# A change to a kernel

A Trainium2 kernel in Tile. Each change is traced through the code before it is run; then its result is given, and at the end why.

## The inputs

From the reference program:

~~~python
D_MODEL = 1024
BATCH = 1
SEQ = 1024
DEPTH = 2
N_MIXERS = 2
EXPAND = 2
D_INNER = EXPAND * D_MODEL
RMS_EPS = 1e-6
GLA_HEADS = 4
GLA_DK = D_MODEL // 2
GLA_DV = D_INNER
GLA_HEAD_K = GLA_DK // GLA_HEADS
GLA_HEAD_V = GLA_DV // GLA_HEADS
GLA_GATE_RANK = 16
GLA_GATE_NORMALIZER = 16.0
GLA_CHUNK = 64
GLA_PROJ = 2 * GLA_DK + 2 * GLA_DV + GLA_GATE_RANK
SSD_HEAD_DIM = 64
SSD_HEADS = D_INNER // SSD_HEAD_DIM
SSD_GROUPS = 8
SSD_HEADS_PER_GROUP = SSD_HEADS // SSD_GROUPS
SSD_STATE = 128
SSD_CONV = 4
SSD_CHUNK = 64
SSD_CONV_DIM = D_INNER + 2 * SSD_GROUPS * SSD_STATE
SSD_PROJ = D_INNER + SSD_CONV_DIM + SSD_HEADS
N_GLA = (DEPTH + 1) // 2
N_SSD = DEPTH // 2
kernel_name = "hybrid_gla_mamba2_interleaved"
_drawn_inputs = setup_inputs
def setup_inputs(seed: int = 0) -> dict:
    key = jax.random.key(seed)
    ks = jax.random.split(key, 17)
    f32 = jnp.float32
    def normal(k, shape, scale):
        return jax.random.normal(k, shape, f32) * scale
    x = jax.random.normal(ks[0], (BATCH, SEQ, D_MODEL), f32)
    norm_w = 1.0 + normal(ks[1], (DEPTH, D_MODEL), 0.02)
    gla_in_proj = normal(ks[2], (N_GLA, D_MODEL, GLA_PROJ), D_MODEL ** -0.5)
    gla_gate_up = normal(ks[3], (N_GLA, GLA_GATE_RANK, GLA_DK), GLA_GATE_RANK ** -0.5)
    gla_gate_bias = normal(ks[4], (N_GLA, GLA_DK), 0.1)
    gla_head_norm = 1.0 + normal(ks[5], (N_GLA, GLA_HEAD_V), 0.02)
    gla_out_proj = normal(ks[6], (N_GLA, GLA_DV, D_MODEL), GLA_DV ** -0.5)
    ssd_in_proj = normal(ks[7], (N_SSD, D_MODEL, SSD_PROJ), D_MODEL ** -0.5)
    ssd_conv_w = normal(ks[8], (N_SSD, SSD_CONV, SSD_CONV_DIM), SSD_CONV ** -0.5)
    ssd_conv_b = normal(ks[9], (N_SSD, SSD_CONV_DIM), 0.02)
    dt0 = jnp.exp(jax.random.uniform(ks[10], (N_SSD, SSD_HEADS), f32, np.log(1e-3), np.log(1e-1)))
    ssd_dt_bias = dt0 + jnp.log(-jnp.expm1(-dt0))
    ssd_a_log = jnp.log(jax.random.uniform(ks[11], (N_SSD, SSD_HEADS), f32, 1.0, 16.0))
    ssd_d = 1.0 + normal(ks[12], (N_SSD, SSD_HEADS), 0.02)
    ssd_gate_norm = 1.0 + normal(ks[13], (N_SSD, D_INNER), 0.02)
    ssd_out_proj = normal(ks[14], (N_SSD, D_INNER, D_MODEL), D_INNER ** -0.5)
    final_norm = 1.0 + normal(ks[15], (D_MODEL,), 0.02)
    return {"x": x, "norm_w": norm_w,
            "gla_in_proj": gla_in_proj, "gla_gate_up": gla_gate_up, "gla_gate_bias": gla_gate_bias,
            "gla_head_norm": gla_head_norm, "gla_out_proj": gla_out_proj,
            "ssd_in_proj": ssd_in_proj, "ssd_conv_w": ssd_conv_w, "ssd_conv_b": ssd_conv_b,
            "ssd_dt_bias": ssd_dt_bias, "ssd_a_log": ssd_a_log, "ssd_d": ssd_d,
            "ssd_gate_norm": ssd_gate_norm, "ssd_out_proj": ssd_out_proj,
            "final_norm": final_norm}
def setup_inputs(seed=0):
    import zlib
    import numpy as np
    out = dict(_drawn_inputs(seed))
    spreads = {}
    factors = {'gla_head_norm': 4.342,
     'ssd_conv_b': 2.975,
     'ssd_d': 7.284,
     'ssd_gate_norm': 4.284,
     'final_norm': 2.861}
    for name, (base, spread) in spreads.items():
        noise = np.random.default_rng([zlib.crc32(name.encode()), seed]).standard_normal(out[name].shape)
        drawn = base * np.exp(spread * noise) if base else spread * noise
        out[name] = __import__('jax').numpy.asarray(drawn.astype(out[name].dtype))
    for name, factor in factors.items():
        out[name] = (out[name] * factor).astype(out[name].dtype)
    return out
~~~

## The kernel

This version passes the check below. Parts that the changes do not touch are left out, as marked.

~~~python
from contextlib import ExitStack
import numpy as np
import concourse.bass as bass
import concourse.tile as tile
from concourse import mybir
from concourse._compat import with_exitstack
from concourse.masks import make_identity
F32 = mybir.dt.float32
F32R = mybir.dt.float32r
U8 = mybir.dt.uint8
AF = mybir.ActivationFunctionType
ALU = mybir.AluOpType
P = 128
T = 512
NT = 2
D = 1024
KB = D // P
NC = T // P
EPS = 1e-6
NTMP = 8
LN_EXP, SILU = "natural_log_exp_and_others", "silu_and_others"
ORDER = mybir.DependencyInfo(mybir.DependencyClass.NoSync, mybir.DependencyReason.DATA)
GH = 4
DI = 2048
QUARTERS = {16: (0, 4), 4: (12, 16), 1: (60, 32)}
N_MASK = 60 + 3 * 32 + 128
N_RAW = 640
SG = 8
C_NORM = 0
C_FIN = C_NORM + 16
C_GB = C_FIN + 8
C_HN = C_GB + 4
C_CW = C_HN + 4
C_CB = C_CW + 128
C_GN = C_CB + 32
C_DS = C_GN + 16
C_DTB = C_DS + 16
C_AL = C_DTB + 1
N_PAR = C_AL + 1
@with_exitstack
def hybrid_kernel(ctx: ExitStack, tc: tile.TileContext, xT, w_in0, w_gk, w_up, w_out0,
                  w_in1, w_dt, w_out1, par, masks, tri, out):
    nc = tc.nc
    V, A, G, PE = nc.vector, nc.scalar, nc.gpsimd, nc.tensor
    dma = nc.sync.dma_start
    def pool(name, bufs, **k):
        return ctx.enter_context(tc.tile_pool(name=name, bufs=bufs, **k))
    cst = pool("cst", 1)
    sb = pool("sb", 1)
    psp = pool("psp", 4, space=bass.MemoryType.PSUM)
    psm = pool("psm", 4, space=bass.MemoryType.PSUM)
    dram = pool("dram", 1, space=bass.MemoryType.DRAM)
    cnt = [0]
    def tl(tag, bufs, shape=(P, T), dt=F32):
        cnt[0] += 1
        return sb.tile(list(shape), dt, name=f"{tag}_{cnt[0]}", tag=tag, bufs=bufs)
    def ps(tag):
        cnt[0] += 1
        return (psp if tag == "pp" else psm).tile([P, T], F32, name=f"{tag}_{cnt[0]}", tag=tag)
    def tmp(n=P):
        t = tl("t", NTMP)
        return t[:] if n == P else t[0:n, :]
    def c3(ap, w=P):
        return ap.rearrange("p (n w) -> p n w", w=w)
    table = [None, None, []]
    def act(out, in_, func, **k):
        name = SILU if func == AF.Silu else LN_EXP
        i = None
        if name != table[0]:
            i = A.preload_act_table_set(name)
            for m in table[2]:
                tc.add_manual_dep(i.ins, m.ins.name, ORDER, reason="table")
            table[:] = name, i, []
        o = A.activation(out, in_, func, **k)
        tc.add_manual_dep(o.ins, table[1].ins.name, ORDER, reason="table")
        table[2].append(o)
        return o
    pr = cst.tile([P, N_PAR], F32, name="pr")
    prn = cst.tile([P, C_FIN], F32, name="prn")
    A.dma_start(prn[:], par[:, 0:C_FIN])
    ident = cst.tile([P, P], F32, name="ident")
    make_identity(nc, ident)
    ones = cst.tile([P, P], F32, name="ones")
    G.memset(ones[:], 1.0)
    one = ones[:, 0:1]
    msk = cst.tile([P, N_MASK], U8, name="msk")
    trim = cst.tile([P, P], F32, name="trim")
    idd = cst.tile([64, 32], F32, name="idd")
    onr = cst.tile([P, P], F32R, name="onr")
    V.tensor_copy(onr[:], ones[:])
    ea_log = cst.tile([32, 1], F32, name="ea_log")
    warm = ps("mb")
    for _ in range(8):
        PE.matmul(warm[:, 0:P], ones[:], ones[:], start=True, stop=True)
    halo = cst.tile([P, 32, 3], F32, name="halo")
    heads = []
    a64 = cst.tile([P, NC, 64], F32, name="a64")
    at = cst.tile([P, NC, P], F32, name="at")
    def late_constants():
        dma(pr[:], par)
        mskf = tmp()
        dma(mskf[:, 0:N_MASK], masks)
        dma(trim[:], tri)
        G.memset(a64[:], 0.0)
        G.memset(at[:], 0.0)
        V.tensor_copy(msk[:], mskf[:, 0:N_MASK])
        V.tensor_tensor(idd[:], ident[0:64, 0:32], ident[0:64, 32:64], op=ALU.add)
        act(ea_log[:], pr[0:32, C_AL:C_AL + 1], AF.Exp)
    def col(c, n=P):
        return (prn if c < C_FIN else pr)[0:n, c:c + 1]
    x1 = [[dram.tile([P, T], F32, name=f"x1_{k}_{t}") for t in range(NT)] for k in range(KB)]
    S_carry = [dram.tile([P, T], F32, name=f"S_{h}") for h in range(GH)]
    a_cum = [dram.tile([32, T], F32, name=f"a_cum_{t}") for t in range(NT)]
    H_carry = [dram.tile([P, 256], F32, name=f"H_{g}") for g in range(SG)]
    y_spill = [[dram.tile([P, T], F32, name=f"y_{k}_{i}") for i in range(2)] for k in range(4)]
    def xsrc(layer, k, t):
        return x1[k][t][:] if layer else xT[k, :, t * T:(t + 1) * T]
    RAWS, SPLIT = 3, 4
    units = []
    raws, parts = {}, {}
    pend = []
    pos = [0]
    END = object()
    lows, unsaved = {}, {}
    def prefetch(i, ahead=RAWS):
        for n in range(len(parts), min(len(raws), i + SPLIT)):
            src, w, _, own, prep = (*units[n], None, None)[:5]
            if prep or src is None:
                parts[n] = prep() if prep else ()
                continue
            if own:
                hi, lo = own()
            else:
                hi, lo = tl("wh", 5, dt=F32R), tl("wl", 5, dt=F32R)
            A.copy(hi[:, 0:w], raws[n][:, 0:w])
            key = src[1]
            if key in lows:
                dma(lo[:, 0:w].bitcast(F32), lows[key][:])
            else:
                G.tensor_tensor(lo[:, 0:w], raws[n][:, 0:w], hi[:, 0:w].bitcast(F32), op=ALU.subtract)
                unsaved[n] = key, lo
            parts[n] = hi, lo
        for n in [n for n in unsaved if n < i + 2]:
            key, lo = unsaved.pop(n)
            lows[key] = dram.tile([P, T], F32, name="low_" + "_".join(map(str, key)))
            dma(lows[key][:], lo[:].bitcast(F32))
        for n in range(len(raws), min(len(units), len(parts) + ahead)):
            src, w = units[n][:2]
            raws[n] = None
            if src is not None:
                raws[n] = tl("wraw", RAWS)
                dma(raws[n][:, 0:w], src[0])
    def flush():
        while pend:
            pend.pop(0)()
    def run(n, sides):
        for _ in range(n):
            i = pos[0]
            prefetch(i)
            after = list(pend)
            pend.clear()
            units[i][2](*parts[i])
            for f in after:
                f()
            pos[0] += 1
            for s in list(sides):
                s[2] += s[1]
                while s[2] >= 1 and s in sides:
                    s[2] -= 1
                    if next(s[0], END) is END:
                        sides.remove(s)
    def drain(g):
        for _ in g:
            pass
    def piece(w, i, hf):
        return w[i][:, hf * T:(hf + 1) * T], (names[id(w)], i, hf)
    names = {id(w_in0): "in0", id(w_out0): "out0", id(w_in1): "in1", id(w_out1): "out1"}
    def mm3(o, lh, ll, rh, rl, first, last):
        m = PE.matmul(o, lh, rh, start=first, stop=False)
        PE.matmul(o, lh, rl, start=False, stop=False)
        return m, PE.matmul(o, ll, rh, start=False, stop=last)
    def rows_units(src, rh, rl, evac):
        box = []
        def half(hf):
            def f(wh, wl):
                if hf == 0:
                    box.append(ps("pp"))
                for k in range(4):
                    ks = slice(k * P, (k + 1) * P)
                    mm3(box[0][:], wh[:, ks], wl[:, ks], rh[4 * hf + k], rl[4 * hf + k],
                        hf == 0 and k == 0, hf == 1 and k == 3)
                if hf == 1:
                    pend.append(lambda: evac(box[0]))
            return f
        return [(piece(*src, hf), T, half(hf)) for hf in range(2)]
    def small_units(src, rh, rl, evac, again=None, bank="pp"):
        box, first = [], len(units)
        def half(hf):
            def prep():
                if hf == 0:
                    box.append(tl("w2", 1, (P, KB, 32)))
                    A.copy(box[0][:], c3(raws[first][:, 0:KB * 32], 32))
                rows = []
                for k in range(4 * hf, 4 * hf + 4):
                    rows.append(tmp())
                    if again:
                        again(k, rows[-1])
                        continue
                    (G if k % 2 else V).tensor_tensor(rows[-1], rh[k].bitcast(F32), rl[k].bitcast(F32), op=ALU.add)
                return rows
            def f(*rows):
                if hf == 0:
                    box.append(ps(bank))
                w, o = box
                for j in range(4):
                    PE.matmul(o[32 * j:32 * (j + 1), :], w[:, 4 * hf + j, :], rows[j], start=(hf == 0), stop=(hf == 1))
                if hf == 1:
                    def sums():
                        a = tmp(32)
                        A.copy(a, o[0:32, :])
                        for j in range(1, 4):
                            V.tensor_tensor(a, o[32 * j:32 * (j + 1), :], a, op=ALU.add)
                        evac(a)
                    pend.append(sums)
            return f, prep
        for hf in range(2):
            f, prep = half(hf)
            units.append((None if hf else (src, None), KB * 32, f, None, prep))
    def rstd_steps(ssum, n, box, var=None, stay=False):
        hi, lo = tl("t", NTMP, dt=F32R)[:], tl("t", NTMP, dt=F32R)[:]
        A.copy(hi, ssum)
        V.tensor_tensor(lo, ssum, hi.bitcast(F32), op=ALU.subtract)
        p = ps("mb")
        PE.matmul(p[:], onr[:], hi, start=True, stop=False)
        PE.matmul(p[:], onr[:], lo, start=False, stop=True)
        yield
        yield from rstd_of(p, n, box, var, stay)
    def rstd_of(p, n, box, var, stay=False):
        v = tmp() if var is None else var
        p = p if isinstance(p, bass.AP) else p[:]
        V.tensor_scalar(v, p, 1.0 / n, EPS, op0=ALU.mult, op1=ALU.add)
        r = p if stay else tl("rstd", 3)[:]
        l = tmp()
        act(l, v, AF.Ln)
        act(l, l, AF.Exp, scale=-0.5)
        newton(V, r, v, l)
        box.append(r)
        yield
    def newton(eng, r, v, l):
        m = tmp()[:, 0:v.shape[1]]
        eng.tensor_tensor(m, v, l, op=ALU.mult)
        eng.scalar_tensor_tensor(m, m, -0.5, l, op0=ALU.mult, op1=ALU.mult)
        eng.scalar_tensor_tensor(r, m, 1.5, l, op0=ALU.add, op1=ALU.mult)
    def square_into(ss, src, first, eng):
        if first:
            A.activation(ss, src, AF.Square)
        else:
            sq = tmp()
            A.activation(sq, src, AF.Square)
            eng.tensor_tensor(ss, ss, sq, op=ALU.add)
    def loader(layer, t):
        tiles = []
        def get(k):
            while len(tiles) < min(KB, k + 3):
                tiles.append(tl("xn", 3))
                dma(tiles[-1][:], xsrc(layer, len(tiles) - 1, t))
            return tiles[k][:]
        return get
    def norm_stats(layer, t, box):
        get = loader(layer, t)
        get(0)
        ss = tl("ss", 3)[:]
        for k in range(KB):
            x = get(k)
            square_into(ss, x, k == 0, V)
            yield
        yield from rstd_steps(ss, D, box)
    def norm_apply(layer, t, box, rh, rl):
        get = loader(layer, t)
        get(0)
        r = box[0]
        for k in range(KB):
            x = get(k)
            h = tmp()
            V.scalar_tensor_tensor(h, x, col(C_NORM + layer * KB + k), r, op0=ALU.mult, op1=ALU.mult)
            a = tl(f"hh{k}", 1, dt=F32R)[:]
            b = tl(f"hl{k}", 1, dt=F32R)[:]
            A.copy(a, h)
            V.tensor_tensor(b, h, a.bitcast(F32), op=ALU.subtract)
            rh.append(a)
            rl.append(b)
            if k % 2:
                yield
    accs, values = {}, []
    def raw_rows(rh, rl, r):
        ss = tl("ss", 3)[:]
        p = None
        def square(k):
            nonlocal p
            if k == 0:
                AP_.activation(ss, accs[0], AF.Square)
                return
            p = ps("mb")[:] if p is None else p
            AP_.activation(p, accs[k], AF.Square)
            V.tensor_tensor(ss, p, ss, op=ALU.add)
        for k in range(KB):
            x = accs[k]
            w = col(C_NORM + k)
            a = tl(f"hh{k}", 1, dt=F32R)[:]
            b = tl(f"hl{k}", 1, dt=F32R)[:]
            A.mul(a, x, w)
            V.scalar_tensor_tensor(b, x, w, a.bitcast(F32), op0=ALU.mult, op1=ALU.subtract)
            rh.append(a)
            rl.append(b)
            for i in ((), (), (0,), (1,), (2, 3), (4,), (5,), (6,))[k]:
                square(i)
            yield
        square(7)
        while not values:
            yield
        m = PE.matmul(p, ones[:], ss, start=True, stop=True)
        tc.add_manual_dep(m.ins, values[-1].ins.name, ORDER, reason="sum")
        drain(rstd_of(p, D, r, None))
        yield
        for c in range(NC):
            PE.matmul(p[:, c:c + 1], ss[:, c * P:(c + 1) * P], one, start=True, stop=True)
        rt = cst.tile([P, 3, NC], F32, name="rtok")
        V.tensor_scalar(rt[:, 0, :], p[:, 0:NC], 1.0 / D, EPS, op0=ALU.mult, op1=ALU.add)
        act(rt[:, 1, :], rt[:, 0, :], AF.Ln)
        act(rt[:, 1, :], rt[:, 1, :], AF.Exp, scale=-0.5)
        newton(V, rt[:, 2, :], rt[:, 0, :], rt[:, 1, :])
        r.append(rt[:, 2, :])
        yield
    class InOrder:
        def __init__(self, e):
            self.e = e
        def __getattr__(self, name):
            f = getattr(self.e, name)
            return lambda *a, **k: tc.keep_in_program_order(f(*a, **k))
    VP, AP_, GP = InOrder(V), InOrder(A), InOrder(G)
    def load_acc(t):
        for k in range(KB):
            accs[k] = tl(f"acc{k}", 1)[:]
            dma(accs[k], xsrc(0, k, t))
            yield
    class Gla:
        def __init__(self, t):
            self.t, self.raw, self.r = t, t == 0, []
            self.rh, self.rl = [], []
            self.q, self.k, self.v, self.g, self.y = {}, {}, {}, {}, {}
        def plain(self, dst, o):
            if self.raw:
                V.tensor_tensor(dst, o, self.r[0][0:dst.shape[0], :], op=ALU.mult)
            else:
                A.copy(dst, o)
        def gk(self):
            def evac(o):
                low = o
                if self.raw:
                    V.tensor_tensor(low, o, self.r[0][0:32, :], op=ALU.mult)
                st = tl("stp", 2, (P, T), F32R)
                G.memset(st[96:P, :].bitcast(F32), 0.0)
                V.tensor_copy(st[0:32, :], low)
                V.tensor_tensor(st[32:64, :], low, st[0:32, :].bitcast(F32), op=ALU.subtract)
                V.tensor_copy(st[64:96, :], low)
                self.low = st[:]
            small_units(w_gk, self.rh, self.rl, evac,
                        (lambda k, row: A.mul(row, accs[k], col(C_NORM + k))) if self.raw else None,
                        "mb" if self.raw else "pp")
        def qkv(self, h, parts="qkv"):
            base, rh, rl = h * 10, self.rh, self.rl
            if "q" in parts:
                self.qk(h)
            if "v" not in parts:
                return
            banks = []
            def vrow(kb):
                def f(wh, wl):
                    if kb == 0:
                        banks.extend(ps("pp") for _ in range(NC))
                    for c in range(NC):
                        cs = slice(c * P, (c + 1) * P)
                        o = banks[c][:]
                        PE.matmul(o, rh[kb][:, cs], wh[:], start=(kb == 0), stop=False)
                        PE.matmul(o, rh[kb][:, cs], wl[:], start=False, stop=False)
                        m = PE.matmul(o, rl[kb][:, cs], wh[:], start=False, stop=(kb == KB - 1))
                    if not values:
                        values.append(m)
                    if kb == KB - 1:
                        def evac():
                            self.v[h] = []
                            for c in range(NC):
                                vt = tl("v", 6)[:]
                                if self.raw:
                                    A.mul(vt, banks[c][:], self.r[1][:, c:c + 1])
                                elif c % 2:
                                    V.tensor_copy(vt, banks[c][:])
                                else:
                                    A.copy(vt, banks[c][:])
                                self.v[h].append(vt)
                        pend.append(evac)
                return f
            for kb in range(KB):
                units.append((piece(w_in0, base + 2 + kb // 2, kb % 2), T, vrow(kb)))
            if self.raw and h == 0:
                self.gk()
        def qk(self, h):
            base = h * 10
            rh, rl = self.rh, self.rl
            def eq(o):
                self.q[h] = tl("m0", 2)[:]
                if self.raw:
                    V.scalar_tensor_tensor(self.q[h], o[:], 128.0 ** -0.5, self.r[0], op0=ALU.mult, op1=ALU.mult)
                else:
                    A.mul(self.q[h], o[:], 128.0 ** -0.5)
            def ek(o):
                self.k[h] = tl("m1", 2)[:]
                self.plain(self.k[h], o[:])
            uq, uk = rows_units((w_in0, base), rh, rl, eq), rows_units((w_in0, base + 1), rh, rl, ek)
            if not (self.raw and h == 0):
                units.extend(uq + uk)
                if h == 0:
                    self.gk()
# ... lines 424 to 426 left out
        FIRST = [(0, 0), (0, 1), (0, 2), (1, 0), (2, 0), (1, 1), (2, 1), (1, 2), (2, 2), (3, 0), (3, 1), (3, 2)]
        def three(self, rows):
            banks, held = [], []
            def unit(hf):
                def f(wh, wl):
                    held.append((wh, wl))
                    if len(held) < 3:
                        return
                    if hf == 0:
                        banks.extend(ps("mb") for _ in rows)
                    steps = self.FIRST if hf == 0 else [(k, n) for k in range(4) for n in range(3)]
                    last = {n: max(i for i, (_, m) in enumerate(steps) if m == n) for n in range(3)}
                    order = [(i, *x, j) for i, x in enumerate(steps) for j in range(3)]
                    if hf == 0:
                        order[0:9] = sorted(order[0:9], key=lambda x: x[3])
                    for i, k, n, j in order:
                        w, r = held[n][j == 2], (self.rl if j == 1 else self.rh)[4 * hf + k]
                        PE.matmul(banks[n][:], w[:, k * P:(k + 1) * P], r, start=(hf == k == j == 0),
                                  stop=(hf == 1 and i == last[n] and j == 2))
                    held.clear()
                    if hf == 1:
                        pend.append(lambda: pend.append(lambda: [e(o) for (_, e), o in zip(rows, banks)]))
                return f
            for hf in range(2):
                for i, _ in rows:
                    units.append((piece(w_in0, i, hf), T, unit(hf)))
        def gate_row(self, h):
            def eg(o):
                g = tl("sg", 4)[:]
                self.plain(g, o[:])
                self.g[h].append(g)
            return eg
        def gate(self, h, n0=0, n1=4):
            if n0 == 0:
                self.g[h] = []
            for vb in range(n0, n1):
                units.extend(rows_units((w_in0, h * 10 + 6 + vb), self.rh, self.rl, self.gate_row(h)))
        def outp(self, h):
            t = self.t
            def unit(fb):
                def f(wh, wl):
                    yh, yl = self.y[h]
                    o = ps("pp")
                    for k in range(4):
                        ks = slice(k * P, (k + 1) * P)
                        mm3(o[:], wh[:, ks], wl[:, ks], yh[k], yl[k], k == 0, k == 3)
                    def evac():
                        V.tensor_tensor(accs[fb], o[:], accs[fb], op=ALU.add)
                        if h == GH - 1:
                            pend.append(lambda: dma(x1[fb][t][:], accs[fb]))
                    pend.append(evac)
                return f
            for fb in range(KB):
                i = (h // 2) * KB + fb
                units.append((piece(w_out0, i, h % 2), T, unit(fb)))
        def mixer(self, h):
            t = self.t
# ... lines 484 to 489 left out
            S = None
            if t:
                S = tl("x", 4)[:]
                dma(S, S_carry[h][:])
            yield
            z = ps("mb")
            PE.matmul(z[:], wup[:], self.low, start=True, stop=True)
            yield
            m, l = tmp(), tmp()
            A.activation(l, z[:], AF.Abs, bias=col(C_GB + h))
            V.tensor_scalar(m, z[:], col(C_GB + h), 0.0, op0=ALU.add, op1=ALU.min)
            act(l, l, AF.Exp, scale=-1.0)
            act(l, l, AF.Ln, bias=one)
            b = tl("m2", 1)[:]
            for c in range(NC):
                cs = slice(c * P, (c + 1) * P)
                V.tensor_tensor_scan(b[:, cs], m[:, cs], l[:, cs], 0.0, op0=ALU.add, op1=ALU.subtract)
            A.copy(z[:], b)
            bz, zc = z[:], c3(z[:])
# ... lines 509 to 529 left out
            def keys(s):
                e = tmp()
                bv = c3(b, s)
                V.tensor_tensor(c3(e, s), bv[:, :, s - 1:s].to_broadcast([P, T // s, s]), c3(bz, s), op=ALU.subtract)
                act(e, e, AF.Exp, scale=1.0 / 16)
                V.tensor_tensor(e, k, e, op=ALU.mult)
                return e
# ... lines 537 to 571 left out
            for c in range(NC):
                cs = slice(c * P, (c + 1) * P)
                PE.transpose(ptk[:, cs], kd[:, cs], ident[:])
            o2 = [tl(tag, 1, (P, 2, T))[:] for tag in ("o0", "o1")]
            flat = [x.rearrange("p n w -> p (n w)") for x in o2]
# ... lines 577 to 586 left out
            def split(c):
                if c < nst:
                    vh, vl = tl("t", NTMP, dt=F32R)[:], tl("t", NTMP, dt=F32R)[:]
                    A.copy(vh, v[c])
                    G.tensor_tensor(vl, v[c], vh.bitcast(F32), op=ALU.subtract)
                    return vh, vl
# ... lines 593 to 596 left out
            def half_columns(o, lhsT, rhs):
                m = PE.matmul(o, lhsT, rhs, start=True, stop=True)
                if last:
                    tc.add_manual_dep(m.ins, last[-1].ins.name, ORDER, reason="columns")
                last.append(m)
            def products(p, kk, qq, w, c0, c1):
                for c in range(c0, c1):
                    for hh in range(2):
                        ks, qs, o = c * P + hh * 64, (2 * (c - c0) + hh) * w, (c - c0) * w
                        half_columns(p[hh * 64:hh * 64 + 64, o:o + w], kk[:, ks:ks + 64], qq[:, qs:qs + w])
                return p[:, 0:(c1 - c0) * w]
# ... lines 608 to 627 left out
            def state(c, parts):
                if c < nst:
                    p = ps("mb")
                    cs = slice(c * P, (c + 1) * P)
                    mm3(p[:], kh[:, cs], kl[:, cs], *parts, True, True)
                    return p
# ... lines 634 to 638 left out
            for c in range(NC):
                cs = slice(c * P, (c + 1) * P)
                po = ps("mb")
                for vb in range(4):
                    vs = slice(vb * P, (vb + 1) * P)
                    if S is not None:
                        PE.matmul(po[:, vs], S[:, vs], qd[:, cs], start=True, stop=False)
                    PE.matmul(po[:, vs], v[c][:, vs], at[:, c, :], start=(S is None), stop=True)
                if c < nst:
                    Sn = tl("x", 4)[:]
                    if S is None:
                        V.tensor_copy(Sn, pst[:])
                    else:
                        V.scalar_tensor_tensor(Sn, S, dec[:, c:c + 1], pst[:], op0=ALU.mult, op1=ALU.add)
                    S = Sn
                    if c == NC - 1:
# ... lines 655 to 668 left out
            yield
            box = []
            yield from rstd_steps(ss, 512, box, stay=True)
            yh, yl = [], []
            self.y[h] = yh, yl
            for vb in range(4):
                u = ps("mb")[:]
                V.scalar_tensor_tensor(u, self.g[h][vb], col(C_HN + vb), box[0], op0=ALU.mult, op1=ALU.mult)
                a = tl("yh", 6, dt=F32R)[:]
                c = tl("yl", 6, dt=F32R)[:]
# ... lines 679 to 683 left out
    class Ssd:
        def __init__(self, t):
            self.t, self.s1 = t, None
            self.rh, self.rl = [], []
            self.b, self.c, self.x, self.z, self.y, self.r = {}, {}, {}, {}, {}, []
        def dt(self):
            def evac(o):
                self.s1 = o
            small_units(w_dt, self.rh, self.rl, evac)
        def steps(self):
            self.gss = tl("ss", 3)[:]
# ... lines 695 to 698 left out
            A.activation(e, self.s1, AF.Abs, bias=bias)
            V.tensor_scalar(m, self.s1, bias, 0.0, op0=ALU.add, op1=ALU.max)
            act(e, e, AF.Exp, scale=-1.0)
            yield
            V.tensor_scalar(u, e, 1.0, None, op0=ALU.add)
            act(l, u, AF.Ln)
            V.scalar_tensor_tensor(u, u, -1.0, e, op0=ALU.add, op1=ALU.subtract)
            act(e, l, AF.Exp, scale=-1.0)
            yield
            V.tensor_tensor(u, u, e, op=ALU.mult)
            V.tensor_tensor(l, l, u, op=ALU.subtract)
            dt = m
            V.tensor_tensor(dt, l, m, op=ALU.add)
            ac, wd = e, u
            V.tensor_scalar(l, dt, ea_log[:], -1.0, op0=ALU.mult, op1=ALU.mult)
            for c in range(NC):
                cs = slice(c * P, (c + 1) * P)
                V.tensor_tensor_scan(ac[:, cs], ones[0:32, 0:1].to_broadcast([32, P]), l[:, cs], 0.0,
                                     op0=ALU.mult, op1=ALU.add)
            dma(a_cum[self.t][:], ac)
            acs = tl("stp", 2, (P, T), F32R)[0:64, :]
# ... lines 720 to 732 left out
            for c in range(NC):
                cs = slice(c * P, (c + 1) * P)
                for j, src in enumerate((ac, dt, wd)):
                    o = (c * 3 + j) * 32
                    PE.transpose(pt[:, o:o + 32], src[:, cs], ident[0:32, 0:32])
            pd = ps("mb")
            PE.matmul(pd[:, 0:32 * NC], onr[0:64, :], ex[:].rearrange("p h c -> p (h c)"), start=True, stop=True)
            yield
            tok = tl("tok", 2, (P, NC, 3, 32))
# ... lines 742 to 745 left out
        def conv(self, si, o, dst):
# ... lines 747 to 750 left out
            for j in range(3):
                s = 3 - j
                V.scalar_tensor_tensor(dst[:, s:], o[:, 0:T - s], col(C_CW + j * 32 + si), dst[:, s:],
                                       op0=ALU.mult, op1=ALU.add)
            if t == 0:
                return
            if not heads:
                ht = cst.tile([P, 2, 32, 3], F32, name="heads")
                for j in range(3):
# ... lines 760 to 762 left out
                    if j:
                        G.tensor_tensor(ht[:, 0, :, 0:n], ht[:, 0, :, 0:n], ht[:, 1, :, 0:n], op=ALU.add)
                heads.append(ht)
            G.tensor_tensor(dst[:, 0:3], dst[:, 0:3], heads[0][:, 0, si, :], op=ALU.add)
        def group(self, g, n0=0, n1=6):
            rh, rl = self.rh, self.rl
            if n0 == 0:
                self.x[g], self.z[g] = [], []
            def eb(o):
                self.b[g] = tl("m0", 2)[:]
                self.conv(16 + g, o, self.b[g])
            def ec(o):
                self.c[g] = tl("m1", 2)[:]
                self.conv(24 + g, o, self.c[g])
            def ex(o):
                x = tl("x", 4)[:]
                self.conv(2 * g + len(self.x[g]), o, x)
                self.x[g].append(x)
            def ez(o):
                z = tl("sg", 4)[:]
                A.copy(z, o[:])
                self.z[g].append(z)
            for i in range(n0, n1):
                units.extend(rows_units((w_in1, g * 6 + i), rh, rl, (eb, ec, ex, ex, ez, ez)[i]))
        def outp(self, j, fbs=range(KB)):
            t = self.t
            def unit(fb):
                def f(wh, wl):
                    o = ps("pp")
                    for k in range(4):
                        ks = slice(k * P, (k + 1) * P)
                        yh, yl = self.y[4 * j + k]
                        mm3(o[:], wh[:, ks], wl[:, ks], yh, yl, k == 0, k == 3)
                    if j == 3:
                        x = tl("xn", 3)
                        dma(x[:], xsrc(1, fb, t))
                    def evac():
                        if j == 0:
                            accs[fb] = tl(f"acc{fb}", 1)[:]
                            A.copy(accs[fb], o[:])
                            return
                        a = accs[fb]
                        V.tensor_tensor(a, o[:], a, op=ALU.add)
                        if j < 3:
                            return
                        V.tensor_tensor(a, a, self.r[0], op=ALU.mult)
                        V.tensor_tensor(a, a, x[:], op=ALU.add)
                        if fb == 0:
                            self.fss = tl("ss", 3)[:]
                        square_into(self.fss, a, fb == 0, V)
                    pend.append(evac)
                return f
            for fb in fbs:
                i = (j // 2) * KB + fb
                units.append((piece(w_out1, i, j % 2), T, unit(fb)))
        def mixer(self, g):
            t, tok, dec = self.t, self.tok, self.dec
            Bt, Ct, X, Z = self.b[g], self.c[g], self.x[g], self.z[g]
            H = [None]
# ... lines 822 to 824 left out
            def bcast(i):
                CD = [tl("v", 6)[:] for _ in range(2)]
                for hh in range(2):
                    h = 4 * g + 2 * i + hh
                    dma(CD[hh], a_cum[t][h:h + 1, :].to_broadcast([P, T]))
                return CD
            def decays(i, CD):
                M = []
                for hh in range(2):
                    h = 4 * g + 2 * i + hh
                    m = tl("raw", 2, (P, N_RAW))[:, 0:T] if i else tl("v", 6)[:]
                    for c in range(NC):
                        cs = slice(c * P, (c + 1) * P)
                        A.activation(m[:, cs], CD[hh][:, cs], AF.Relu, bias=tok[:, c, 0, h:h + 1], scale=-1.0)
                    M.append(m)
                return M
            def exps(M, CD):
                for hh in range(2):
                    act(M[hh], M[hh], AF.Exp, scale=-1.0)
                for hh in range(2):
                    hs = slice(hh * 64, (hh + 1) * 64)
                    act(CD[0][hs, :], CD[hh][hs, :], AF.Exp)
            n0 = 0 if t else P
            def outputs(Ms):
                p = [(ps("mb"), ps("mb")) for _ in Ms]
                for i in range(len(Ms)):
                    for c in range(NC):
                        cs = slice(c * P, (c + 1) * P)
                        if H[c] is not None:
                            last = PE.matmul(p[i][0][:, cs], H[c][:, i * P:(i + 1) * P], Ct[:, cs],
                                             start=True, stop=True)
                for i in reversed(range(len(Ms))):
                    for c in range(NC):
                        cs = slice(c * P, (c + 1) * P)
                        for hh in (1, 0):
                            fs = slice((2 * i + hh) * 64, (2 * i + hh + 1) * 64)
                            m = PE.matmul(p[i][1][hh * 64:(hh + 1) * 64, cs], xdt[:, c, fs], Ms[i][hh][:, cs],
                                          start=True, stop=True)
                            tc.add_manual_dep(m.ins, last.ins.name, ORDER, reason="columns")
                            last = m
                return p
            def gated(i, p, CD):
                kb = 2 * g + i
                po, py = p
                y = tmp()
                V.scalar_tensor_tensor(y, X[i], col(C_DS + kb), py[:], op0=ALU.mult, op1=ALU.add)
                V.tensor_tensor(CD[0][:, n0:], po[:, n0:], CD[0][:, n0:], op=ALU.mult)
                G.tensor_tensor(y[:, n0:], y[:, n0:], CD[0][:, n0:], op=ALU.add)
                G.tensor_tensor(y, y, Z[i], op=ALU.mult)
                return y
# ... lines 875 to 895 left out
            CD = bcast(0)
# ... lines 897 to 905 left out
            for c in range(NC):
                cs = slice(c * P, (c + 1) * P)
                PE.matmul(pcb[:, cs], Bt[:, cs], Ct[:, cs], start=True, stop=True)
            for c in range(NC):
                cs = slice(c * P, (c + 1) * P)
                PE.transpose(pb[:, cs], Bt[:, cs], ident[:])
            px = [ps("mb") for _ in range(2)]
            for c in range(NC):
                for i in range(2):
                    o = (c % 2) * 256 + i * P
                    PE.transpose(px[c // 2][:, o:o + P], X[i][:, c * P:(c + 1) * P], ident[:])
            M = decays(0, CD)
            yield
# ... lines 919 to 947 left out
            for c in range(nst):
# ... lines 949 to 952 left out
                else:
                    V.tensor_tensor(c3(Hn, 64), c3(H[c], 64),
                                    dec[:, 4 * g:4 * g + 4, c:c + 1].to_broadcast([P, 4, 64]), op=ALU.mult)
                    V.tensor_tensor(Hn, Hn, s, op=ALU.add)
                H.append(Hn)
                if c == NC - 1:
# ... lines 959 to 982 left out
            if g == SG - 1:
# ... lines 984 to 987 left out
                else:
                    self.var, rinv = tl("v", 6)[:], tl("v", 6)[:]
                    p = ps("mb")
                    PE.matmul(p[:], ones[:], self.gss, start=True, stop=False)
                    PE.matmul(p[:], ones[:], self.gsq, start=False, stop=True)
                    yield from rstd_of(p, DI, self.r, self.var)
                    V.tensor_tensor(rinv, self.var, self.r[0], op=ALU.mult)
# ... lines 995 to 997 left out
        def final(self):
            box = []
            yield from rstd_steps(self.fss, D, box)
            for fb in range(KB):
                a = accs[fb]
                V.scalar_tensor_tensor(a, a, col(C_FIN + fb), box[0], op0=ALU.mult, op1=ALU.mult)
                dma(out[fb, :, self.t * T:(self.t + 1) * T], a)
                yield
        def reload(self):
            for k in range(4):
                self.y[4 + k] = tl(f"hh{k}", 1, dt=F32R)[:], tl(f"hl{k}", 1, dt=F32R)[:]
                for part in range(2):
                    dma(self.y[4 + k][part].bitcast(F32), y_spill[k][part][:])
                yield
        def outp_half(self, hf):
# ... lines 1013 to 1015 left out
            def own(fb):
                def f():
                    n = (fb + 4) % KB
                    self.w[fb] = tl(f"hh{n}", 1, dt=F32R)[:], tl(f"hl{n}", 1, dt=F32R)[:]
                    return self.w[fb]
                return f
            def unit(fb):
                def f(*_):
                    wh, wl = self.w[fb]
                    if hf == 0 and fb < 2:
                        for i in range(KB - 1) if fb == 0 else (KB - 1,):
                            VP.tensor_tensor(accs[i], accs[i], self.xr[i], op=ALU.add)
                    o = ps("mb" if fb % 2 else "pp")[:, 0:256]
                    for k in range(4):
                        ks = slice(k * P, (k + 1) * P)
                        yh, yl = self.y[12 + k]
                        m, n = mm3(o, wh[:, ks], wl[:, ks], yh[:, ts], yl[:, ts], k == 0, k == 3)
                        if hf and fb and not k:
                            tc.add_manual_dep(m.ins, self.prior.ins.name, ORDER, reason="end")
                    self.prior = n
                    def evac():
                        u, sq = accs[fb][:, ts], self.sq[hf]
                        VP.tensor_tensor(u, o, u, op=ALU.add)
                        if fb and (fb < KB - 1 or not hf):
                            VP.tensor_tensor(sq[0], sq[fb - 1] if fb > 1 else self.var[:, ts], sq[0], op=ALU.add)
                        if fb == 5:
                            self.ot = [c3(tl(*(("wh", 5) if hf else ("v", 6)))[:], 256) for _ in range(4)]
                        if fb > (5 if hf else 4):
                            AP_.mul(self.ot[(fb - 1) // 2][:, (fb - 1) % 2, :], accs[fb - 1][:, ts], col(C_FIN + fb - 1))
                        sq[fb] = (tl("ss", 3)[:] if fb == 0 else tmp() if fb > (KB - 3 if hf else KB - 2) else ps("pp")[:])[:, 0:256]
                        AP_.activation(sq[fb], u, AF.Square)
                    pend.append(evac)
                return f
            for fb in range(KB):
                if hf == 0:
                    units.append((piece(w_out1, KB + fb, 1), T, unit(fb), own(fb)))
                else:
                    units.append((None, 0, unit(fb)))
        def final_half(self, hf):
            if hf == 0:
# ... lines 1056 to 1058 left out
            for i in (0, KB - 2, KB - 1) if hf else (0, KB - 1):
                PE.matmul(p, ones[:], self.sq[hf][i], start=(i == 0), stop=(i == KB - 1))
            ot = self.ot
            o = [ot[fb // 2][:, fb % 2, :] for fb in range(KB)]
# ... lines 1063 to 1070 left out
            VP.scalar_tensor_tensor(m, m, -0.5, l, op0=ALU.mult, op1=ALU.mult)
            VP.scalar_tensor_tensor(r, m, 1.5, l, op0=ALU.add, op1=ALU.mult)
            yield
            AP_.copy(p, r)
# ... lines 1075 to 1090 left out
    def block(side, *fs):
        n0 = len(units)
        for f in fs:
            f()
        seq.append((len(units) - n0, side))
    def first(p):
        if p == 0:
            return (lambda: ph[0].qkv(0),)
        if p == 1:
            return (lambda: ph[1].qkv(0),)
        return lambda: ph[p].group(0, 0, 2), lambda: ph[p].dt(), lambda: ph[p].group(0, 2, 6)
    box = [[] for _ in ph]
    class Lazy:
        def __init__(self, f):
            self.f, self.g = f, None
        def __iter__(self):
            return self
        def __next__(self):
            if self.g is None:
                self.g = self.f()
            return next(self.g)
    def stats(p):
        return Lazy(lambda: norm_stats(p // 2, p % 2, box[p]))
    def apply(p):
        return Lazy(lambda: norm_apply(p // 2, p % 2, box[p], ph[p].rh, ph[p].rl))
    def mixq(g, h, rate):
        return [[Lazy(lambda: g.mixer(h)), rate, 0.0]]
    def faster(side, rate):
        side[1] = rate
        yield
    block([[Lazy(lambda: rows), 1.0, 0.0]], *first(0))
    for p in range(2):
        g = ph[p]
        for h in range(GH):
# ... lines 1125 to 1137 left out
            else:
                block(mix, lambda: g.gate(h))
                block([[apply(p + 1), 0.6, 0.0]], *o)
                if p == 0:
                    block([], *first(1))
                else:
                    block([[Lazy(ph[2].steps), 1.2, 0.0]], *first(2))
    for p in range(2, 4):
        s = ph[p]
        for g in range(SG):
# ... lines 1148 to 1155 left out
            elif g == SG - 1:
                if p == 2:
                    side.append([apply(3), 0.6, 0.0])
                    block(side, lambda: s.outp(2))
                    block([[Lazy(ph[3].steps), 1.2, 0.0]], *first(3))
                else:
                    block([[Lazy(s.reload), 2.0, 0.0]], lambda: s.outp(2))
# ... lines 1163 to 1176 left out
            else:
                block(side, *nxt)
    xs, rows = load_acc(0), raw_rows(ph[0].rh, ph[0].rl, ph[0].r)
    def weights(n, c0, c1):
        if n not in raws:
            raws[n] = tl("wraw", RAWS) if n < RAWS else tl("x", 4)
        dma(raws[n][:, c0:c1], units[n][0][0][:, c0:c1])
    def split(n, c0, c1):
        if n not in parts:
            parts[n] = tl("yh", 6, dt=F32R), tl("yl", 6, dt=F32R)
            unsaved[n + 9.5] = units[n][0][1], parts[n][1]
        hi, lo = parts[n]
        (A.copy if c1 > P else V.tensor_copy)(hi[:, c0:c1], raws[n][:, c0:c1])
        G.tensor_tensor(lo[:, c0:c1], raws[n][:, c0:c1], hi[:, c0:c1].bitcast(F32), op=ALU.subtract)
    plan = {0: [(n, 0, P) for n in range(3)], 1: [(0, P, T)], 2: [(1, P, T), (2, P, T)],
            4: [(3, 0, T), (4, 0, T)], 5: [(5, 0, T)]}
    for k in range(KB):
# ... lines 1194 to 1196 left out
        for w in plan.get(k, ()):
            if k == 0:
                split(*w)
        next(rows)
        for w in plan.get(k, ()):
            if k:
# ... lines 1203 to 1217 left out
def _cols(v):
    return np.ascontiguousarray(v.reshape(-1, P).T)
def _slab(w):
    n = w.shape[0] // P
    return w.reshape(n, P, w.shape[1]).transpose(1, 0, 2).reshape(P, -1)
# ... lines 1223 to 1242 left out
    def outw(wo):
        return np.stack([_slab(wo[kg * 1024:(kg + 1) * 1024, fb * P:(fb + 1) * P])
                         for kg in range(2) for fb in range(KB)])
# ... lines 1246 to 1276 left out
_ORDER = ["xT", "w_in0", "w_gk", "w_up", "w_out0", "w_in1", "w_dt", "w_out1", "par", "masks", "tri"]
def kernel(**inputs):
    import concourse.bacc as bacc
    from concourse.bass_utils import run_bass_kernel_spmd
    arrays = _layout(inputs)
    nc = bacc.Bacc("TRN2", target_bir_lowering=False, num_devices=1)
    args = [nc.dram_tensor(n, arrays[n].shape, mybir.dt.from_np(arrays[n].dtype), kind="ExternalInput").ap()
            for n in _ORDER]
    out = nc.dram_tensor("out", (KB, P, 1024), F32, kind="ExternalOutput").ap()
    with tile.TileContext(nc, schedule_with_timeline_sim=True) as tc:
        hybrid_kernel(tc, *args, out)
    r = run_bass_kernel_spmd(nc, [arrays], core_ids=[0])
    return np.ascontiguousarray(r.results[0]["out"].reshape(1024, 1024).T).reshape(1, 1024, 1024)
~~~

## The check

Each version is built for the chip and then run in the instruction-level simulator with its race detector on. The run must end, and the outputs must be finite and agree with the reference within bounds. A version can fail by a data race, a semaphore race, a deadlock, NaN or inf, wrong values, a read of memory that it has not written, or a refusal by the build. The simulator fills memory that was never written with NaN and refuses most reads of bytes that still belong to an earlier tile. Tile gives a tile its slot at its first write; tiles of one tag take their slots in the order in which the code first writes them, while other ready work may be reordered; a deadlock over slots is found when the kernel is built. The race detector takes semaphore waits and drains, with what follows from them, as order. Queue order serves between TensorE's matmuls and transposes, except in the row-tile case below; on another engine it does not order a compute instruction's write after an earlier compute instruction's read, whatever the distance. It also counts as data races, when nothing orders them, two engines on one PSUM bank and 32-partition quadrant, reads included; two matmuls from different row tiles of one tiling mode into one bank and quadrant; and two Pool instructions in which different Q7 cores both read or both write the same 16 partitions, the cores being counted from each operand's start partition. A wait on an engine's compute instruction covers its earlier compute instructions. Most reads of SBUF or PSUM bytes last written under another tensor's name are refused, padding included.

## Change 1, to the kernel above

~~~diff
--- before.py
+++ after.py
@@ -194,7 +194,7 @@
             return f
         return [(piece(*src, hf), T, half(hf)) for hf in range(2)]
     def small_units(src, rh, rl, evac, again=None, bank="pp"):
-        box, first = [], len(units)
+        box, made, first = [], ([], []), len(units)
         def half(hf):
             def prep():
                 if hf == 0:
@@ -204,16 +204,20 @@
                 for k in range(4 * hf, 4 * hf + 4):
                     rows.append(tmp())
                     if again:
-                        again(k, rows[-1])
+                        made[hf].append(again(k, rows[-1]))
                         continue
-                    (G if k % 2 else V).tensor_tensor(rows[-1], rh[k].bitcast(F32), rl[k].bitcast(F32), op=ALU.add)
+                    made[hf].append((G if k % 2 else V).tensor_tensor(rows[-1], rh[k].bitcast(F32), rl[k].bitcast(F32),
+                                                                      op=ALU.add))
                 return rows
             def f(*rows):
                 if hf == 0:
                     box.append(ps(bank))
                 w, o = box
                 for j in range(4):
-                    PE.matmul(o[32 * j:32 * (j + 1), :], w[:, 4 * hf + j, :], rows[j], start=(hf == 0), stop=(hf == 1))
+                    m = PE.matmul(o[32 * j:32 * (j + 1), :], w[:, 4 * hf + j, :], rows[j], start=(hf == 0), stop=(hf == 1))
+                    if j == 0:
+                        for i in made[hf]:
+                            tc.add_manual_dep(m.ins, i.ins.name, ORDER, reason="rows")
                 if hf == 1:
                     def sums():
                         a = tmp(32)
~~~

### Trace

1. The hunks, in order.
 - `box, made, first = [], ([], []), len(units)`: adds a Python pair of lists, one per half.
 - In `prep`: stores what `again(k, rows[-1])` or the row's `tensor_tensor` returns. Operands, engines and tag "t" are the same.
 - In `f`: names the matmul `m`. At j == 0 it adds `ORDER` (NoSync) edges to the four row makers of that half. It touches `o` (tag "pp" or "mb"), `w` and `rows`, all with the same indices.

2. `made` and tuple unpacking. `([], [])` indexed by `hf` in 0, 1 is in range. Each `small_units` call builds its own pair, so gk and dt do not mix. `first` still takes `len(units)` before the two appends, so `raws[first]` is unchanged. For hf=0, k runs 0..3 and `made[0]` gets 4 entries. For hf=1, k runs 4..7 and `made[1]` gets 4. `prefetch` calls `prep()` once per n, because n starts at `len(parts)`.

3. Does every stored entry have `.ins`? The raw gk passes `lambda k, row: A.mul(row, accs[k], col(C_NORM + k))`, an expression lambda that returns the builder's result rather than None. The else branch stores a V or G `tensor_tensor` result. Passing code uses `.ins` on `A.activation` and `PE.matmul` results, and `InOrder` hands engine builder results of `tensor_tensor` and `mul` to the tile context. Nothing printed suggests a None.

4. Is the edge the right way round? In `act`, `tc.add_manual_dep(o.ins, table[1].ins.name, ...)` makes the later activation follow the preload. So the first argument is the later one. Here `m.ins` comes first and the row maker second: the matmul follows the rows. `run` calls `prefetch(i)` before `units[i][2](*parts[i])`, so the makers are traced before `m`. Every new edge points backwards in the trace, and no cycle arises from the edges alone.

5. Could the edges close a cycle through "t" slots (NTMP 8)? Previously row 0's slot could be freed by j=0 before row 3 existed. Now row 3 must be written first. With SPLIT=4, both halves' preps precede the first half's matmuls: r0..r3, then r4..r7. Matmul j=0 of half 0 needs only r0..r3, since `made[0]` stops there. So r7 may still take a slot that half 0 releases. A jam needs five earlier "t" tiles held past r3 by work that comes later.
 - Phase 0: units 0-5 are the q, k and first gate rows, units 6-13 are v rows and gk is 14 and 15, prepared at i=11 and 12. `raw_rows` takes "t" only inside `rstd_of` (v, l, m), drained without a yield. The v units take wh/wl/v.
 - Phase 1: q and k are units 0-3, gk is 4 and 5, prepared at i=1 and 2, and the block's side list is `[]`. The preceding `norm_apply` ends each `h` after its two readers.
 - Phases 2 and 3: dt is units 4 and 5 after `group(0, 0, 2)`. `steps` needs `self.s1`, which `sums` writes after the matmuls, so its printed computation on s1 comes after r7. The rest of `steps` and `conv` is partly left out. Slots go at first write, so early `tmp()` calls hold nothing.
 Five long holders do not appear.

6. Half 1, with the last values: j=0 needs r4..r7. Half 0's four matmuls sit ahead of it and release r0..r3, independently of r4..r7. The slots suffice.

7. The PSUM bank. `o` takes its slot at the j=0 matmul of half 0, perhaps slightly later than before. In phase 0 the bank is "mb" of four. The A.mul makers read `accs` and `prn` columns and need no "mb" bank, so holding that matmul for them closes no loop. Row tile and quadrants are unchanged: K is 128, and output j lies in quadrant j.

8. Data waits. Do r0..r3 still have a real wait? The edge is NoSync and supplies none. Matmuls j=1..3 read `rows[1..3]` and keep their own tracked dependencies. Matmul j=0 reads `rows[0]`, whose maker is also in `made[hf]`, so a tracked true dependency and a NoSync edge share one pair. A builder that let the weaker replace the stronger would leave j=0 racing V or A on r0. The printed lines show an edge being added and nothing removing the access-history one. The Trainium skill does not say. This remains the one open risk.

9. Cross-engine NoSync: the printed uses join instructions on one engine, while these join PE to V, G and A. For rows 1..3 the order is needed only for scheduling, since the real reads wait at j=1..3. A late completion therefore harms nothing.

10. Weighing: arithmetic, buffers and indices are unchanged. The edges point backwards and the slot chain stays open. The riskiest access is j=0's read of `rows[0]`, closed by its own operand in `PE.matmul(..., rows[j], ...)`. A race there would be the first fault, and a slot deadlock the second. A pass is forecast.

Verdict before the run: it passes the check (chance of passing: 76 in 100).

### Result

The version passed the check.

## Why change 1 passed

A near version deadlocked:

~~~text
DeadlockException: Deadlock detected!
Tile xn_2655_12552 (needed by I-12553, InstDMACopy from kernel.py::802) is waiting for a slot of tag 'xn' of pool 'sb' (bufs=3); all of that tag's slots are held by xn_2634_12463, xn_2643_12495, xn_2649_12523.
Tile t_2477_11714 (needed by I-11715, InstTensorTensor from kernel.py::209) is waiting for a slot of tag 't' of pool 'sb' (bufs=8); all of that tag's slots are held by t_2464_11655, t_2465_11657, t_2466_11659, t_2467_11661, t_2473_11703, t_2474_11708, t_2475_11710, t_2476_11712.
[cut]
~~~

From that version to this one:

~~~diff
--- before.py
+++ after.py
@@ -195,5 +195,5 @@
         return [(piece(*src, hf), T, half(hf)) for hf in range(2)]
     def small_units(src, rh, rl, evac, again=None, bank="pp"):
-        box, made, first = [], [], len(units)
+        box, made, first = [], ([], []), len(units)
         def half(hf):
             def prep():
@@ -205,8 +205,8 @@
                     rows.append(tmp())
                     if again:
-                        made.append(again(k, rows[-1]))
+                        made[hf].append(again(k, rows[-1]))
                         continue
-                    made.append((G if k % 2 else V).tensor_tensor(rows[-1], rh[k].bitcast(F32), rl[k].bitcast(F32),
-                                                                  op=ALU.add))
+                    made[hf].append((G if k % 2 else V).tensor_tensor(rows[-1], rh[k].bitcast(F32), rl[k].bitcast(F32),
+                                                                      op=ALU.add))
                 return rows
             def f(*rows):
@@ -217,5 +217,5 @@
                     m = PE.matmul(o[32 * j:32 * (j + 1), :], w[:, 4 * hf + j, :], rows[j], start=(hf == 0), stop=(hf == 1))
                     if j == 0:
-                        for i in made[-4:]:
+                        for i in made[hf]:
                             tc.add_manual_dep(m.ins, i.ins.name, ORDER, reason="rows")
                 if hf == 1:
~~~

The easy place to break is which rows the first matmul of half 0 must follow. `run` calls `prefetch(i)` before the unit, and `prefetch` prepares the units below `i + SPLIT`, with `SPLIT` 4, so both halves' `prep` calls are traced before half 0's `f`. The line that keeps it right is `for i in made[hf]:`; with `made` as `([], [])`, half 0 takes only rows 0 to 3.

In the near version `made` was one list of eight entries by then, so `made[-4:]` named rows 4 to 7. Half 0's first matmul had to follow row 7, while rows 0 to 3 stay held until half 0's matmuls read them. Rows 0 to 7 fill all eight slots of tag "t", and one more live tile closes the loop.

The message shows this shape: t_2477 waits, and its writer is a tensor_tensor at the edited statement. Likely t_2464 to t_2467 are rows 0 to 3, t_2474 to t_2476 rows 4 to 6, t_2477 row 7 and t_2473 another value; the message does not label them. The "xn" wait is likely a consequence.

The deciding rule, from the code and the message: an added order edge must not make a slot's reader wait for a tile that needs that slot.

On a chip. No chip run of this version is shown, and a pass in the simulator leaves that open.

The trace in hindsight. The forecast was right. Step 5 decided it: `made[0]` stops at row 3, so row 7 may take a slot that half 0 releases.

False in step 5: `raw_rows` takes "t" "only inside `rstd_of`"; its later `newton(V, rt[:, 2, :], ...)` also calls `tmp()`. Not mentioned there: printed `split` gives units 0 to 5 "yh" and "yl" tiles. Neither changes the count of long holders.

Step 5's "Five long holders do not appear" rested partly on left-out `steps` and `conv`. Step 8's doubt, that a NoSync edge might replace the tracked wait on `rows[0]`, is settled for the simulator: no race was reported.

To carry over. When an order edge is added from a list that prefetching code fills, work out what the list holds when the consumer is traced, and check that the consumer is not made to follow a tile that needs a slot the consumer itself releases.
